# A change to a kernel

A Trainium2 kernel in Tile. Each change is traced through the code before it is run; then its result is given, and at the end why.

## The inputs

From the reference program:

~~~python
D_MODEL = 1024
BATCH = 1
SEQ = 256
DEPTH = 1
GRID_W = 64
CTX_LEN = 256
D_MIX = D_MODEL
D_POOL = D_MIX // 2
POOL_WINDOWS = (2, 4, 8, 16)
POOL_GW = D_POOL // len(POOL_WINDOWS)
D_ATTN = D_MIX - D_POOL
NA_HEADS = 8
NA_HEAD_DIM = D_ATTN // NA_HEADS
NA_KH_MAX = 8
NA_KW = 16
D_IN = D_POOL + 3 * D_ATTN
PEER_HEADS = 8
PEER_NKEYS = 128
PEER_N_EXPERTS = PEER_NKEYS * PEER_NKEYS
PEER_TOPK = 16
PEER_DKEY = 256
PEER_TOKEN_BLOCK = 128
N_MOD = 6
EPS = 1e-6
HG_HEADS = 8
HG_DK = 128
HG_DV = 128
HG_WIDTH = HG_HEADS * HG_DK
HG_VWIDTH = HG_HEADS * HG_DV
HG_CHUNK = 64
NSA_HEADS = 16
NSA_KV = 4
NSA_GROUP = NSA_HEADS // NSA_KV
NSA_DH = 64
NSA_WIDTH = NSA_HEADS * NSA_DH
NSA_KVW = NSA_KV * NSA_DH
CMP_LEN = 32
CMP_STRIDE = 16
CMP_HIDDEN = 256
SEL_BLOCK = 64
SEL_TOPK = 16
WINDOW = 512
Q_BLOCK = 64
ROPE_THETA = 500000.0
ROPE_DIM = NSA_DH // 4
D_FF = 4 * D_MODEL
PLE_DIM = 256
NEG = -1e30
N_IN = int(sum(IN_SIZES))
_drawn_inputs = setup_inputs
def setup_inputs(seed=0):
    out = dict(first_inputs(seed))
    for name, value in second_inputs(seed + 1).items():
        if name != "x":
            out[name + "_2"] = value
    return out
def setup_inputs(seed=0):
    import zlib
    import numpy as np
    out = dict(_drawn_inputs(seed))
    spreads = {}
    factors = {'ada_b': 3.403, 'norm1_g': 3.552, 'na_rpb': 8.0, 'cmp_pe_k_2': 8.0, 'norm2_g': 3.219}
    for name, (base, spread) in spreads.items():
        noise = np.random.default_rng([zlib.crc32(name.encode()), seed]).standard_normal(out[name].shape)
        drawn = base * np.exp(spread * noise) if base else spread * noise
        out[name] = jnp.asarray(drawn.astype(out[name].dtype))
    for name, factor in factors.items():
        out[name] = (out[name] * factor).astype(out[name].dtype)
    return out
~~~

## The kernel

This version passes the check below. Parts that the changes do not touch are left out, as marked.

~~~python
import math
from contextlib import ExitStack
import numpy as np
import concourse.bass as bass
import concourse.tile as tile
from concourse import mybir
from concourse.masks import make_identity
F32 = mybir.dt.float32
F32R = mybir.dt.float32r
BF16 = mybir.dt.bfloat16
U32 = mybir.dt.uint32
AF = mybir.ActivationFunctionType
ALU = mybir.AluOpType
AX = mybir.AxisListType
PSUM = bass.MemoryType.PSUM
EPS = 1e-6
NEG = -1e30
D = 1024
# ... lines 19 to 66 left out
def _layout(inputs):
    a = {k: np.asarray(v) for k, v in inputs.items()}
    I = _shape_constants()
    I["x"] = a["x"][0].reshape(2, 128, D)
    I["ctx"] = a["ctx"][0].reshape(2, 128, D)
# ... lines 72 to 74 left out
    I["ada_2"] = np.ascontiguousarray(a["ada_w"][0][:, 2048:].reshape(8, 128, 4, D).transpose(2, 0, 1, 3))
# ... lines 76 to 92 left out
    bias = np.where(inside[None], rpb[:, ro, co], np.float32(NEG))
    I["bias"] = np.ascontiguousarray(bias.reshape(8, 2, 128, T)).astype(np.float32)
# ... lines 95 to 99 left out
    I["final_g"] = a["final_g"].reshape(1, D)
# ... lines 101 to 133 left out
def _plan():
# ... lines 135 to 146 left out
    for h in range(8):
        if h == 4:
            p += [("w2_nq", 1, k) for k in range(4)]
        for i, w in enumerate(("w2_hq", "w2_hf")):
            p.append((w, h))
            if h < 2:
                p.append(("cw1_v", 2 * h + i))
# ... lines 154 to 159 left out
class Feed:
# ... lines 161 to 164 left out
    def fetch(self):
        while len(self.blocks) < min(len(self.keys), self.used + self.ahead):
# ... lines 167 to 169 left out
            self.blocks.append(w)
# ... lines 171 to 173 left out
    def next(self):
# ... lines 175 to 180 left out
class Engine:
# ... lines 182 to 191 left out
    def cost(self, op, out, args, kwargs):
# ... lines 193 to 201 left out
        at = sum(hasattr(x, "shape") for x in [kwargs.get("scale"), kwargs.get("bias"), *args[1:]])
# ... lines 203 to 215 left out
    def add(self, key):
        super().add(key)
        self.time[key] = self.net.done.get(self.net.who(), (0.0, ""))
class Net:
    def __init__(self, tc, I, out):
        self.tc, self.nc, self.I, self.out = tc, Engines(self, tc.nc), I, out
        self.plan = _plan()
        self.used = self.loaded = self.high = self.low = 0
        self.blocks = {}
        self.late = []
# ... lines 226 to 232 stand in the diff
        nc, tc = self.nc, self.tc
        self.es = es
        self.const = es.enter_context(tc.tile_pool(name="const", bufs=1))
        self.stream = es.enter_context(tc.tile_pool(name="stream", bufs=3))
        self.res = es.enter_context(tc.tile_pool(name="res", bufs=1))
        self.ident = self.const.tile([128, 128], F32, name="ident")
        make_identity(tc.nc, self.ident)
        self.identr = self.const.tile([128, 128], F32R, name="identr")
        tc.nc.scalar.activation(self.identr, self.ident, AF.Copy)
        self.nhalf = self.const.tile([128, 16], F32, name="nhalf")
# ... lines 243 to 248 left out
    def psum(self, es, name, npt=4, nacc=4):
        self.ps = es.enter_context(self.tc.tile_pool(name=name, bufs=4, space=PSUM, reuse_waits="tile"))
        self.npt, self.nacc, self.rings = npt, nacc, {}
    def acc(self, name):
        return self.ps.tile([128, 512], F32, name=name, tag="acc", bufs=self.nacc)
    def pt(self, name, hold=1):
        return self.ring(self.ps, [128, 512], name, "pt", self.npt, hold)
    def ring(self, pool, shape, name, tag, bufs, hold):
# ... lines 257 to 264 left out
        r.append((g, self.steps.get(g, 0) + 1 + hold))
        return pool.tile(shape, F32, name=name, tag=tag, bufs=bufs)
    def advance(self, g, force=False):
        self.running.append(g)
        self.steps.setdefault(g, 0)
        self.force.append(force)
        r = next(g, self)
# ... lines 272 to 283 left out
    def prepare(self, more=0, held=0):
# ... lines 285 to 298 left out
        while self.high < last(2 - held):
            wh = self.stream.tile([128, 1024], F32R, name="w_hi", tag="w_hi", bufs=3)
            self.running.append(("w", self.high))
            nc.scalar.activation(wh, self.blocks[self.high][0], AF.Copy)
            self.running.pop()
            self.blocks[self.high].append(wh)
# ... lines 305 to 307 left out
    def low_part(self, engine=None):
        w, wh = self.blocks[self.low]
        wl = self.stream.tile([128, 1024], F32R, name="w_lo", tag="w_lo", bufs=3)
        self.running.append(("w", self.low))
        if engine is None:
            there = self.done["w", self.low][0] + HOP
            by = lambda e, t: max(self.busy[e], there) + t
            engine = self.nc.gpsimd if by("pool", 2.3) < by("dve", 1.14) + self.offload else self.nc.vector
        engine.tensor_tensor(wl, w, wh.bitcast(F32), op=ALU.subtract)
        self.running.pop()
        self.blocks[self.low].append(wl)
# ... lines 319 to 330 left out
    def count(self, engine, cost):
        who = self.who()
        t, last = self.done.get(who, (0.0, engine))
        self.busy[engine] = max(self.busy[engine], t + (0.0 if last == engine else 0.33 if last == "pe" else HOP)) + cost
        self.done[who] = self.busy[engine], engine
# ... lines 336 to 339 left out
    def ready(self, *keys):
# ... lines 341 to 344 left out
        if not self.force[-1] and self.done[who][0] + HOP > self.busy["pe"] - self.margin:
# ... lines 346 to 352 left out
    def step(self, force=False):
        while self.wait and len(self.active) < self.depth:
            self.active.append(self.wait.pop(0))
        if not force and max(self.busy["dve"], self.busy["act"]) > self.busy["pe"] + self.backlog:
            return False
        self.active = [g for g in self.active if g not in self.ended]
        for g in list(self.active):
            if g in self.ended:
                continue
            if force or self.done[g][0] + HOP <= self.busy["pe"] - self.margin:
                if self.advance(g, force) != "blocked":
                    return True
        if force:
            assert self.wait, "nothing can go on"
            self.active.append(self.wait.pop(0))
# ... lines 368 to 373 left out
                self.step(True)
    def flush(self):
        late, self.late = self.late, []
        for f in late:
            self.running.append(f)
            self.done[f] = self.busy["pe"], "pe"
            f()
            self.running.pop()
    def apart(self, g):
        self.running.append(g)
# ... lines 384 to 390 stand in the diff
        if low():
            self.low_part()
        self.flush()
        while True:
            if low():
                self.low_part()
            if not self.step():
                break
    def split(self, hi, lo, x, scalar=False):
        if scalar:
# ... lines 401 to 403 left out
        self.nc.vector.tensor_tensor(lo, x, hi.bitcast(F32), op=ALU.subtract)
    def rstd(self, ss, n, name="rstd"):
        k = ss.shape[1]
        v = self.small.tile([128, k], F32, name="ms" + str(k), tag="ms" + str(k))
        self.nc.vector.tensor_scalar(v, ss, 1.0 / n, EPS, op0=ALU.mult, op1=ALU.add)
        r = self.small.tile([128, k], F32, name=name + str(k), tag="rstd" + str(k))
        self.nc.gpsimd.tensor_tensor(r, v, self.nhalf[:, :k], op=ALU.pow)
        return r
    def sumsq(self, pool, x, vector=False):
        nc = self.nc
        junk = pool.tile([128, D], F32, name="junk", tag="junk", bufs=1)[:, :x.shape[1]]
        ss = self.small.tile([128, 1], F32, name="ss", tag="ss")
# ... lines 416 to 420 left out
    def normed(self, pool, x, vector=True):
        nc = self.nc
        r = self.rstd(self.sumsq(pool, x), D)
        y = pool.tile([128, D], F32, name="normed", tag="normed", bufs=2)
# ... lines 425 to 429 left out
    def transposed(self, rows, k2):
        p = self.pt("tp")
        for s in range(2):
            kc = 2 * k2 + s
            for tt in range(2):
                self.nc.tensor.transpose(p[:, s * 256 + tt * 128:s * 256 + (tt + 1) * 128],
                                         rows[tt][:, kc * 128:(kc + 1) * 128], self.ident)
        return p
    def parts(self, hi, lo, p):
        self.nc.scalar.activation(hi, p, AF.Copy)
        self.nc.vector.tensor_tensor(lo, p, hi.bitcast(F32), op=ALU.subtract)
    def to_cols(self, pool, rows, hi, lo, scale=None, shift=None, k2s=range(4)):
        for k2 in k2s:
            p = self.transposed(rows, k2).rearrange("p (s t) -> p s t", s=2)
            kc = slice(2 * k2, 2 * k2 + 2)
# ... lines 445 to 447 left out
            if shift is None:
                list(self.scaled_parts(hi[:, kc], lo[:, kc], p, (2 * k2, 2 * k2 + 1), scale))
                continue
            xt = pool.tile([128, 2, T], F32, name="xt", tag="xt", bufs=2)
            for s in range(2):
                k = 2 * k2 + s
                self.nc.scalar.activation(xt[:, s], p[:, s], AF.Identity, scale=scale[:, k:k + 1], bias=shift[:, k:k + 1])
            self.split(hi[:, kc], lo[:, kc], xt)
    def scaled_parts(self, hi, lo, p, ks, scale):
# ... lines 457 to 459 left out
        for i, k in enumerate(ks):
            self.nc.vector.scalar_tensor_tensor(lo[:, i], p[:, i], scale[:, k:k + 1], hi.bitcast(F32)[:, i],
                                                op0=ALU.mult, op1=ALU.subtract)
    def to_cols_of(self, tt, rows, hi, lo, scale=None):
        nc = self.nc
        t = slice(tt * 128, tt * 128 + 128)
        for h in range(2):
            ks = slice(4 * h, 4 * h + 4)
            p = self.pt("tp").rearrange("p (i t) -> p i t", i=4)
            for i in range(4):
                kc = 4 * h + i
                nc.tensor.transpose(p[:, i], rows[:, kc * 128:(kc + 1) * 128], self.ident)
# ... lines 472 to 488 left out
    def gemm_rows(self, xh, xl, name, evac, at=(), nk2=4, tts=(0, 1), between=None, before=None, lead=None, last=False):
# ... lines 490 to 499 left out
        for k in ks:
# ... lines 501 to 503 left out
            if len(tts) > 2 and k[0] == nk2 - 1:
                for tt in tts:
                    for s in range(2):
                        product(k[0], s, tt, *ws[0][1:])
                    self.late.append(lambda tt=tt: evac(tt, accs[tt]))
# ... lines 509 to 514 left out
            else:
                for tt in tts:
# ... lines 517 to 525 left out
                    if k[-1] == nk2 - 1:
                        self.late.append(lambda tt=tt: evac(tt, accs[tt]))
            if between:
                between()
        if not last and len(tts) == 2:
            for tt in tts:
                self.late.append(lambda tt=tt: evac(tt, accs[tt]))
    def gemm_cols(self, xh, xl, name, at, n, evac):
# ... lines 534 to 540 left out
        self.late.append(lambda: evac(a))
# ... lines 542 to 545 left out
        nc.scalar.activation(th, cc, AF.Tanh, scale=0.5)
# ... lines 547 to 553 left out
    def mod_cols(self, pool, feed, c, out, beside=None):
        nc = self.nc
        acc = self.acc("mod")
        for k2 in range(4):
            w = feed.next()
# ... lines 559 to 564 left out
        def evac():
            r = pool.tile([128, 512], F32, name="modr", tag="gx", bufs=2)
            nc.scalar.activation(r, acc, AF.Copy)
            self.side(turn(r), first=True)
        def turn(r):
            p = self.pt("modt", 0)
            for i in range(4):
                nc.tensor.transpose(p[:, i * 128:(i + 1) * 128], r[:, i * 128:(i + 1) * 128], self.ident)
            nc.vector.tensor_tensor(out, p.rearrange("p (i m) -> p i m", m=128)[:, :, 0:128:64],
                                    self.adabc[:, 4 * c:4 * c + 4, None].to_broadcast([128, 4, 2]), op=ALU.add)
            self.marks.add(("mod", c))
            yield
        self.late.append(evac)
    def mod_beside(self, pool, feed, c, out):
        nc = self.nc
        a = pool.tile([128, 2, 512], F32, name="mbes", tag="ada")
        def turn():
            p = self.pt("mb", 0)
            for i in range(4):
                for v in range(2):
                    nc.tensor.matmul(p[:, 2 * i + v:2 * i + v + 1], a[:, v, i * 128:(i + 1) * 128], self.ones[:, :1],
                                     start=True, stop=True)
            nc.vector.tensor_tensor(out, p[:, :8].rearrange("p (i v) -> p i v", v=2),
                                    self.adabc[:, 4 * c:4 * c + 4, None].to_broadcast([128, 4, 2]), op=ALU.add)
            self.marks.add(("mod", c))
            yield
        def steps():
            for k2 in range(4):
                w = feed.next()
# ... lines 594 to 601 left out
                if k2 == 3:
                    self.side(turn())
# ... lines 604 to 606 left out
    def mod_steps(self, pool, feed, done, a=None):
# ... lines 608 to 610 left out
        if not given:
            if n > 1:
                self.until(("msum", n - 1))
            a = pool.tile([128, D], F32, name="msum", tag="msum", bufs=1)
        for kc in range(8):
            w = feed.next()
# ... lines 617 to 621 left out
            if kc == 7:
                if given:
                    self.late.append(lambda: done(a))
# ... lines 625 to 631 left out
    def mod_rows(self, dst, b, a):
        nc = self.nc
        for half in range(2):
            s = slice(half * 512, half * 512 + 512)
            p = self.pt("mr")
            nc.tensor.matmul(p, self.ones, a[:, s], start=True, stop=True)
            nc.vector.tensor_tensor(dst[half], p, b[half], op=ALU.add)
    def mod_col(self, out, chunk, a):
        nc = self.nc
        p = self.pt("mc")
# ... lines 642 to 644 left out
    def first(self):
        nc, I, tc = self.nc, self.I, self.tc
        self.hh = self.res.tile([128, 8, T], F32R, name="hh")
        self.hl = self.res.tile([128, 8, T], F32R, name="hl")
        self.g2 = self.res.tile([128, 8], F32, name="g2")
        with ExitStack() as es:
            self.psum(es, "ps1")
            self.small = es.enter_context(tc.tile_pool(name="small", bufs=4))
            pool = es.enter_context(tc.tile_pool(name="b1", bufs=1))
            self.modulation(pool)
            self.x = [self.res.tile([128, D], F32, name=f"x{t}") for t in range(2)]
            ctx = [pool.tile([128, D], F32, name=f"ctx{t}") for t in range(2)]
            n1 = self.load(pool, "n1", [128, 8], I["norm1"])
            n2 = self.load(pool, "n2", [128, 8], I["norm2"])
            big = pool.tile([128, 4, D], F32, name="ring", tag="khl")
            ring = [big[:, i] for i in range(4)]
            for t in ("mh", "ml"):
                r = pool.tile([128, 2, D], F32, name="ring2", tag=t)
                ring += [r[:, 0], r[:, 1]]
            keys = []
            for nt in MODS:
                for k in range(4):
                    keys.append(("ada_1", nt, k))
                    if (nt, k) in BESIDE:
                        keys.append(("ada_1", 1, BESIDE.index((nt, k))))
# ... lines 670 to 683 left out
            xn = [pool.tile([128, D], F32, name="normed", tag="normed", bufs=2) for _ in range(2)]
            def norms(rows, out):
                rs = [self.rstd(self.sumsq(pool, r), D) for r in rows]
# ... lines 687 to 690 left out
            def cols(h):
                c = slice(4 * h, 4 * h + 4)
# ... lines 693 to 695 left out
                for k2 in (2 * h, 2 * h + 1):
                    ps = [self.transposed(y, k2) for y in (xn, ctx)]
                    yield
                    xm = pool.tile([128, 2, 512], F32, name="xm", tag="pT", bufs=3)
                    for s in range(2):
                        kc = 2 * k2 + s
                        for i in range(2):
                            nc.scalar.activation(xm[:, s, i * T:(i + 1) * T], ps[i][:, s * T:(s + 1) * T], AF.Identity,
                                                 scale=s1[:, kc, i:i + 1], bias=sh1[:, kc, i:i + 1])
# ... lines 705 to 730 left out
            sh2 = self.sh2 = self.const.tile([128, 8], F32, name="sh2")
            sc2 = pool.tile([128, 8], F32, name="sc2")
            def rest(k2):
# ... lines 734 to 737 left out
                g1 = pool.tile([128, D], F32, name="g1", tag="ctx0")
                halved = lambda x: [x[:, :512], x[:, 512:]]
                gb = self.load(pool, "gb", [128, D], I["ada_b"][:, 2 * D:3 * D].to_broadcast([128, D]), tag="normed", bufs=2)
                feed = Feed(self, [("ada_2", c, k) for c in range(4) for k in range(8)],
                            lambda i: pool.tile([128, D], F32, name="w_ada", tag=("ctx1", "junk", "ada")[i % 3]), 2, nc.gpsimd)
                def mods():
                    yield from self.mod_steps(pool, feed, lambda a: self.mod_rows(halved(g1), halved(gb), a))
                    yield from self.mod_steps(pool, feed, lambda a: self.mod_col(sh2, 3, a))
# ... lines 746 to 752 left out
                self.tick, self.pause, self.next = step, 2.4, self.busy["pe"] + 2.4
# ... lines 754 to 760 left out
            px = pool.tile([128, 2, 512], F32, name="px", tag="normed", bufs=2)
            rows = pool.tile([128, 4, 2, 128], F32, name="rows", tag="normed", bufs=2)
# ... lines 763 to 766 left out
            self.keys0 = self.load(self.res, "keys0", [128, 2, 128], I["keys"][:, :2], nc.sync)
            bias, near = {}, {}
            def load_bias(h):
                for tt in range(2):
                    if h > 1:
                        self.until(("bias", h - 2, tt), lambda: near[h - 2, tt])
                    bias[h, tt] = self.load(pool, "bias", [128, T], I["bias"][h, tt], nc.sync, bufs=4)
            def pooled(g):
                p = self.pt("pool")
# ... lines 776 to 781 left out
                p = self.pt("pool2")
# ... lines 783 to 788 left out
            for b in range(4):
                if b == 3:
                    self.gemm_rows(xh, xl, "wi_pool", lambda tt, a: nc.scalar.activation(px[:, tt], a, AF.Copy))
                    self.flush()
                    self.side(*[pooled(g) for g in range(4)], first=True)
                for i in range(4 if b > 1 else 0):
                    k = 2 * b - 4 + i // 2, i % 2
                    self.until(("s", *k), lambda: near[k])
                qs = pool.tile([128, 2, T], F32R, name="qs", tag="qs", bufs=2)
                kh, kl = khl[:, b % 2, 0], khl[:, b % 2, 1]
                load_bias(2 * b)
                def ev_q(a, qs=qs):
                    nc.scalar.activation(qs[:, 0], a, AF.Copy, scale=0.125)
# ... lines 802 to 807 stand in the diff
                            near[k] = self.neighbours(pool, *k, qs, kh, kl, vr, rows[:, b], mh, ml, bias[k])
# ... lines 809 to 814 stand in the diff
            self.until(("msum", 1))
            s2 = self.s2 = self.const.tile([128, 8], F32, name="s2")
            for g in range(4):
                self.until(("pool", g))
            accs = [[self.acc("wo") for tt in range(2)] for n in range(2)]
            ss = [self.small.tile([128, 2], F32, name="ss2", tag="ss2") for tt in range(2)]
            def evac(n, tt):
                c = slice(n * 512, n * 512 + 512)
                t = pool.tile([128, 512], F32, name="gx", tag="gx", bufs=2)
                nc.vector.tensor_tensor(t, accs[n][tt], g1[:, c], op=ALU.mult)
                nc.vector.tensor_tensor(self.x[tt][:, c], self.x[tt][:, c], t, op=ALU.add)
            def square(n, tt):
                c = slice(n * 512, n * 512 + 512)
                t = pool.tile([128, 512], F32, name="sq", tag="gx", bufs=2)
                nc.scalar.activation(t, self.x[tt][:, c], AF.Square, accum_out=ss[tt][:, n:n + 1])
                if n == 1:
                    nc.vector.tensor_scalar(ss[tt][:, 0:1], ss[tt][:, 0:1], 1.0 / D, EPS, op0=ALU.mult, op1=ALU.add)
            def product(n, tt, k2, wh, wl):
                for s in range(2):
                    kc = 2 * k2 + s
                    c, w = slice(tt * 128, tt * 128 + 128), slice(s * 512, s * 512 + 512)
# ... lines 836 to 838 left out
            for k2 in range(3):
                for h in range(4 if k2 == 2 else 0):
                    self.until(("h", h))
                for n in range(2):
# ... lines 843 to 845 left out
                    if k2 == 2 and n == 0:
                        upto(3)
                        self.until(("msum", 3))
                        nc.vector.scalar_tensor_tensor(s2, sc2, 1.0, n2, op0=ALU.add, op1=ALU.mult)
            upto(4)
            self.tick = None
            self.drain()
            ws = [self.block("w_out", n, 3, held=n, more=-n) for n in range(2)]
            self.prepare(held=1)
            for n in range(2):
                product(n, 0, 3, *ws[n])
                evac(n, 0)
                square(n, 0)
# ... lines 859 to 879 stand in the diff
                    k = 4 * h + i
                    if engine is nc.vector:
                        nc.vector.tensor_scalar(xt[:, i], p[:, i], s2[:, k:k + 1], sh2[:, k:k + 1], op0=ALU.mult, op1=ALU.add)
                    else:
                        nc.scalar.activation(xt[:, i], p[:, i], AF.Identity, scale=s2[:, k:k + 1], bias=sh2[:, k:k + 1])
                return xt
            def both(tt, h, xt, high):
                c = slice(tt * 128, tt * 128 + 128)
                hi, lo = [a[:, 4 * h:4 * h + 4, c] for a in (self.hh, self.hl)]
                if high is nc.vector:
                    nc.vector.tensor_copy(hi, xt)
                else:
                    nc.scalar.activation(hi, xt, AF.Copy)
                return lambda: nc.vector.tensor_tensor(lo, xt, hi.bitcast(F32), op=ALU.subtract)
# ... lines 894 to 902 stand in the diff
            xt = shift(ps[1], 1, nc.vector)
            low()
            self.low_part(nc.vector)
            both(0, 1, xt, nc.vector)()
            scale(1)
            a = self.acc("q0")[:, :256]
            for h in range(2):
                wh, wl = self.block("wq0", h, held=1 + h, more=-h)
# ... lines 911 to 918 stand in the diff
            for i in range(2):
# ... lines 920 to 927 stand in the diff
        nc.scalar.activation(y[:, 512:], self.x[tt][:, 512:], AF.Copy, scale=self.r2[tt])
    def neighbours(self, pool, h, tt, qs, kh, kl, vr, rows, mh, ml, bias):
        nc = self.nc
        b, e = h // 2, h % 2
        s = self.pt("s")
        r, t = slice(64 * e, 64 * e + 64), slice(tt * 128, tt * 128 + 128)
        self.mm3(s, qs[r, 0, t], qs[r, 1, t], kh[r], kl[r], True, True)
        self.marks.add(("s", h, tt))
        yield
        nc.vector.tensor_tensor(s[:, :T], s[:, :T], bias, op=ALU.add)
        self.marks.add(("bias", h, tt))
        m = self.ring(self.small, [128, 1], "m", "m", 4, 0)
        nc.vector.tensor_reduce(m, s, axis=AX.X, op=ALU.max, negate=True)
        pr = self.ring(pool, [128, 512], "pr", "pr", 3, 1)
        z = self.ring(self.small, [128, 1], "z", "z", 4, 2)
        nc.scalar.activation(pr, s, AF.Exp, bias=m, accum_out=z)
        yield
        p = self.pt("prT", 0)
        for kb in range(4):
            nc.tensor.transpose(p[:, kb * 128:(kb + 1) * 128], pr[:, kb * 128:(kb + 1) * 128], self.ident)
# ... lines 948 to 950 left out
        o = self.pt("o")[:, :64]
        for kb in range(4):
            nc.tensor.matmul(o, pT[:, kb], vr[kb][:, h * 64:h * 64 + 64], start=kb == 0, stop=kb == 3)
        rz = self.ring(self.small, [128, 1], "rz", "rz", 4, 1)
# ... lines 955 to 958 left out
        if e and tt:
            yield from self.ready(*[("r", 2 * b + i, t) for i in range(2) for t in range(2)])
            p = self.pt("oT")[:, :T]
            for t in range(2):
                nc.tensor.transpose(p[:, t * 128:(t + 1) * 128], rows[:, t], self.ident)
# ... lines 964 to 967 left out
    def peer(self):
        nc, I, tc = self.nc, self.I, self.tc
        with ExitStack() as es:
# ... lines 971 to 983 left out
            def queries():
                for b in [*range(2, 16), 0, 1]:
                    if b % 2 == 0:
                        qT = pool.tile([128, 2, T], F32, name="qT", tag="qT", bufs=2)
                    wh, wl = self.block("wq", b)
                    a = self.acc("gc")[:, :T]
                    for kc in range(8):
                        self.mm3(a, wh[:, kc * 128:(kc + 1) * 128], wl[:, kc * 128:(kc + 1) * 128],
                                 self.hh[:, kc], self.hl[:, kc], kc == 0, kc == 7)
# ... lines 993 to 995 left out
                    nc.scalar.activation(qT[:, b % 2], a, AF.Copy)
# ... lines 997 to 999 left out
                    ps = {tt: self.pt("sc") for tt in ((0, 1) if b > 1 else (1,))}
                    for tt, p in ps.items():
                        score(p, lambda i: qT[:, i, tt * 128:(tt + 1) * 128], b - 1)
                    yield
                    for tt, p in ps.items():
# ... lines 1005 to 1014 left out
            def topk(tt, h):
# ... lines 1016 to 1029 left out
                def experts(a, n, m):
                    s, bits = slice(a, a + n), m.bit_length() - 1
# ... lines 1032 to 1079 left out
                nc.vector.tensor_scalar(g, tv, tv[:, 0:1], None, op0=ALU.subtract)
# ... lines 1081 to 1088 left out
            def advance(budget, upto):
                st["budget"] = min(st["budget"], 0.0) + budget
                while st["budget"] > 0 and st["head"] <= min(upto, 15) and heads[st["head"]] in st["scored"]:
                    if st["topk"] is None:
                        st["topk"] = topk(*heads[st["head"]])
                    c = next(st["topk"], None)
# ... lines 1095 to 1098 left out
            def gather(upto):
                while st["gathered"] < min(256, upto):
# ... lines 1101 to 1104 left out
                    rows[i] = pool.tile([128, 2 * D], F32, name="uv", tag="uv", bufs=NB)
# ... lines 1106 to 1108 left out
            def token_rows(tt):
                xr[tt] = self.ps.tile([128, D], F32, name="xr", tag="xr", bufs=1)
                for k in range(8):
                    for part in (self.hh, self.hl):
                        nc.tensor.matmul(xr[tt][:, k * 128:(k + 1) * 128], part[:, k, tt * 128:tt * 128 + 128], self.identr,
                                         start=part is self.hh, stop=part is self.hl)
            macs, va = [], {}
            def dot(i):
                a, ga, c = [pool.tile([128, 1], F32, name=n, tag=n, bufs=4) for n in ("dots", "ga", "c")]
                nc.vector.scalar_tensor_tensor(rows[i][:, :D], rows[i][:, :D], 1.0, xr[i // 128], op0=ALU.mult, op1=ALU.mult, accum_out=a)
# ... lines 1119 to 1121 left out
                nc.scalar.activation(d, self.ident, AF.Copy, scale=c)
                macs.append((i, d))
            def add_up(lag=1):
                while len(macs) > lag:
                    i, d = macs.pop(0)
                    tt, j = divmod(i, 128)
                    if j == 0:
                        va[tt] = [self.acc(f"va{n}") if tt else self.ps.tile([128, 512], F32, name=f"va{n}", tag=f"va{n}", bufs=1)
                                  for n in range(2)]
                    for n in range(2):
                        nc.tensor.matmul(va[tt][n], d, rows[i][:, D + n * 512:D + n * 512 + 512], start=j == 0, stop=j == 127)
                    del rows[i]
            g2 = []
            def gate(h):
                if not g2:
                    g2.append(pool.tile([128, D], F32, name="g2r", tag="g2r"))
                p = self.pt("g2")
                for k in range(4):
                    d = pool.tile([128, 128], F32, name="diag", tag="diag", bufs=6)
                    nc.scalar.activation(d, self.ident, AF.Copy, scale=self.g2[:, 4 * h + k:4 * h + k + 1])
                    nc.tensor.matmul(p[:, k * 128:(k + 1) * 128], self.ones, d, start=True, stop=True)
                yield
                nc.scalar.activation(g2[0][:, 512 * h:512 * h + 512], p, AF.Copy)
            def v_end(tt, n):
                c = slice(n * 512, n * 512 + 512)
                t = pool.tile([128, 512], F32, name="vg", tag="vg", bufs=1)
                nc.vector.tensor_tensor(t, va[tt][n], g2[0][:, c], op=ALU.mult)
# ... lines 1149 to 1162 stand in the diff
            while st["head"] < 1:
                advance(0.1, 0)
            cols = self.to_cols_of(0, self.x[0], self.hh, self.hl, self.fp)
            gates = [gate(h) for h in range(2)]
            after = {114 + 2 * i: lambda i=i: next(gates[i // 2], None) for i in range(4)}
            after |= {129: lambda: v_end(0, 0), 130: lambda: v_end(0, 1)}
            after |= {i: lambda: next(cols, None) for i in (132, 134, 136)}
            for i in range(256):
                while 16 * st["head"] < min(256, i + NB):
                    if heads[st["head"]] not in st["scored"]:
                        next(q)
                    advance(0.1, 15)
                gather(i + NB)
                if i == 128:
                    assert next(q, None) is None
# ... lines 1178 to 1180 left out
                for _ in range(2 if i < 8 else i % 8 < 7):
                    next(q, None)
# ... lines 1183 to 1187 left out
            t = max(self.busy.values())
            self.busy, self.ahead = dict.fromkeys(self.busy, t), None
# ... lines 1190 to 1193 left out
        nc.scalar.activation(out, x, AF.Tanh, scale=0.5)
        nc.vector.tensor_scalar(out, out, 0.5, 0.5, op0=ALU.mult, op1=ALU.add)
    def second(self):
        nc, tc, I = self.nc, self.tc, self.I
        self.small = self.es.enter_context(self.tc.tile_pool(name="small2", bufs=4, reuse_waits="tile"))
        self.marks = Marks(self)
        self.psum(self.es, "ps2")
        with ExitStack() as es:
# ... lines 1202 to 1209 left out
            with tc.tile_pool(name="nsa", bufs=1, reuse_waits="tile") as pool:
                fg = pool.tile([128, D], F32, name="fg", tag="nT", bufs=4)
                self.prepare(1)
                def lead():
                    nc.sync.dma_start(fg, I["final_g"].to_broadcast([128, D]))
                    list(self.to_cols_of(1, self.x[1], self.hh, self.hl, self.fp))
                    self.side(*[self.scales(pool, t, fg) for t in range(2)], *[self.scale_row(pool, t) for t in range(2)])
                compress = self.nsa_in(pool, lead)
                for h in range(8):
                    if h == 4:
                        self.queries(pool, 1)
                    self.gemm_cols(self.hh, self.hl, "w2_hq", h, T, lambda a, h=h: self.hgrn_q(pool, h, a))
                    next(compress, None)
                    self.gemm_cols(self.hh, self.hl, "w2_hf", h, T, lambda a, h=h: self.hgrn_f(pool, h, a))
                    next(compress, None)
                for n in range(2):
# ... lines 1226 to 1228 left out
                    self.gemm_rows(self.hh, self.hl, "w2_hi", ev, at=(n,))
# ... lines 1230 to 1232 left out
    def scales(self, pool, t, fg):
        nc = self.nc
        x = self.x[t]
        junk = pool.tile([128, D], F32, name="junk", tag="nT", bufs=4)
        s0, s1 = [self.small.tile([128, 1], F32, name=n, tag=n) for n in ("sc0", "sc1")]
        nc.scalar.activation(junk, x, AF.Square, accum_out=s0)
        r = self.rstd(s0, D)
# ... lines 1240 to 1245 left out
        u = self.rstd(s1, D)
# ... lines 1247 to 1251 left out
        nc.scalar.activation(x, x, AF.Copy, scale=r)
        self.marks.add(("R", t))
    def scale_row(self, pool, t):
# ... lines 1255 to 1257 left out
        nc.vector.tensor_scalar(d, self.ident, self.R[:, t:t + 1], None, op0=ALU.mult)
        yield
        p = self.pt("RT")
# ... lines 1261 to 1264 left out
    def hgrn_q(self, pool, h, a):
# ... lines 1266 to 1269 left out
        self.late.append(lambda: nc.vector.scalar_tensor_tensor(self.hq[:, h], self.hq[:, h], 1.0, z, op0=ALU.add, op1=ALU.mult))
    def hgrn_f(self, pool, h, a):
# ... lines 1272 to 1275 left out
        self.late.append(lambda: nc.vector.tensor_scalar(self.hf[:, h], self.hf[:, h], self.lc[:, h:h + 1],
                                                         self.lb[:, h:h + 1], op0=ALU.mult, op1=ALU.add))
    def rope_rows(self, pool, x, tt, n):
# ... lines 1279 to 1284 left out
        nc.vector.tensor_tensor(a, ts[0], ts[1], op=ALU.subtract)
        nc.vector.tensor_tensor(b, ts[2], ts[3], op=ALU.add)
    def nsa_in(self, pool, lead):
        nc, I = self.nc, self.I
        consts = []
        def const(name, shape, src):
            consts.append((pool.tile(shape, F32, name=name, tag=name), src))
# ... lines 1292 to 1302 left out
        def first():
# ... lines 1304 to 1306 left out
            nc.gpsimd.tensor_copy(self.identb, self.ident)
            lead()
        flat = {k: pool.tile([128, 16, 2, 64], F32R, name="flat" + k, tag="qT", bufs=2) for k in "kv"}
# ... lines 1310 to 1315 left out
        def kv0(tt, a):
# ... lines 1317 to 1320 left out
            def turn():
                for q in range(2):
                    p = self.pt("x2t")
                    for i in range(4):
                        nc.tensor.transpose(p[:, i * 128:(i + 1) * 128], r[:, 4 * q + i].rearrange("p a d -> p (a d)"),
                                            self.ident)
                    yield
                    pv = p.rearrange("p (g t) -> p g t", g=4)
                    x2 = X2["kv"[q]]
                    nc.scalar.activation(x2[:64, :, tt * 128:(tt + 1) * 128], pv[:64], AF.Copy)
                    if tt == 0:
                        nc.scalar.activation(x2[64:, :, 0:127], pv[64:, :, 1:], AF.Copy)
                    else:
                        nc.scalar.activation(x2[64:, :, 127:255], pv[64:], AF.Copy)
                self.marks.add(("x2", tt))
                if tt == 1:
                    yield from self.ready(("x2", 0))
                    for k in "kv":
                        yield
                        xv = X2[k].rearrange("p g (n r) -> p r g n", r=16)
                        f = pool.tile([128, 16, 4, 16], F32, name="flat", tag="nT", bufs=4)
                        nc.vector.memset(f[:, :, :, 15:], 0.0)
                        for c in range(2):
                            nc.vector.tensor_tensor(f[:, 8 * c:8 * c + 8, :, :15], xv[:, 0:16:2, :, c:c + 15],
                                                    pe[k][:, 8 * c:8 * c + 8, None, None].to_broadcast([128, 8, 4, 15]),
                                                    op=ALU.add)
                        yield
                        fv = f.rearrange("p c g n -> p c (g n)")
                        nc.scalar.activation(flat[k][:, :, 0], fv, AF.Copy)
                        nc.vector.tensor_tensor(flat[k][:, :, 1], fv, flat[k].bitcast(F32)[:, :, 0], op=ALU.subtract)
                        self.marks.add(("flat", k))
            self.side(turn())
        def kv_rot(br):
            def evac(tt, a):
# ... lines 1355 to 1360 left out
                def turn():
                    self.rope_rows(pool, r, tt, 4)
                    yield
                    rh = pool.tile([128, 4, 2, 64], F32R, name="krh", tag="nP1", bufs=3)
                    rl = pool.tile([128, 4, 2, 64], F32R, name="krl", tag="vbd", bufs=2)
                    self.split(rh, rl, r[:, :, None, :].to_broadcast([128, 4, 2, 64]))
                    for src, dst in ((rh, self.kh), (rl, self.kl)):
                        yield
                        p = self.pt("krt", 0)
                        for g in range(4):
                            nc.tensor.transpose(p[:, g * 128:(g + 1) * 128],
                                                src.bitcast(F32)[:, g].rearrange("p a d -> p (a d)"), self.ident)
                        nc.scalar.activation(dst[:, :, br, tt * 128:(tt + 1) * 128],
                                             p.rearrange("p (g t) -> p g t", g=4), AF.Copy)
                    self.marks.add(("k", br, tt))
                self.side(turn())
# ... lines 1377 to 1380 left out
        def compress(k):
            self.until(("flat", k))
            hp = self.acc("hid")[:, :256]
            for c4 in range(4):
                wh, wl = self.block("cw1_" + k, c4)
                for s in range(4):
                    c = 4 * c4 + s
                    w = slice(s * 256, s * 256 + 256)
# ... lines 1389 to 1393 left out
                if c4 == 3:
                    self.late.append(lambda: self.side(hidden(k, hp), first=True))
                yield
        def hidden(k, hp):
# ... lines 1398 to 1400 left out
            p = self.pt("hidT")
            for hb in range(2):
                nc.tensor.transpose(p[:, hb * 128:(hb + 1) * 128], r[:, hb * 128:(hb + 1) * 128], self.ident)
# ... lines 1404 to 1417 left out
            if k == "k":
                yield
                p = self.pt("kc")
# ... lines 1421 to 1427 left out
        def gates(a):
# ... lines 1429 to 1432 left out
            def turn():
                self.sigmoid(z, z)
                yield
                p = self.pt("gtt")
                for tt in range(2):
                    nc.tensor.transpose(p[:, tt * 128:(tt + 1) * 128], z[:, tt * 128:(tt + 1) * 128], self.ident)
                yield
                nc.scalar.activation(self.gt.rearrange("p t b h -> p t (b h)"),
                                     p.rearrange("p (t m) -> p t m", m=128)[:, :2, :48], AF.Copy)
                self.marks.add("gates")
            self.side(turn())
        self.hid = hid
        self.gemm_rows(self.hh, self.hl, "w2_kv", kv0, at=(0,), lead=first)
        self.gemm_rows(self.hh, self.hl, "w2_kv", kv_rot(0), at=(1,))
        self.gemm_rows(self.hh, self.hl, "w2_kv", kv_rot(1), at=(2,))
        self.gemm_cols(self.hh, self.hl, "w2_ng", None, T, gates)
        ck = compress("k")
        self.queries(pool, 0, between=lambda: next(ck))
        self.depth, self.margin, self.backlog, self.offload = SIDE_B
        return compress("v")
    def queries(self, pool, hf, between=None):
# ... lines 1454 to 1456 left out
        qT = pool.tile([128, 8, T], F32R, name="qT", tag="qT", bufs=2)
        def evac(tt, a):
            r = pool.tile([128, 8, 64], F32, name="qr", tag="qr", bufs=2)
            nc.scalar.activation(r, a.rearrange("p (h d) -> p h d", h=8), AF.Copy, scale=self.R8[:, tt:tt + 1])
            def turn():
                p = self.pt("qut", 0)
                for pr in range(4):
                    nc.tensor.transpose(p[:, pr * 128:(pr + 1) * 128],
                                        r[:, 2 * pr:2 * pr + 2].rearrange("p a d -> p (a d)"), self.ident)
                nc.scalar.activation(qTu[:, :, tt * 128:(tt + 1) * 128], p.rearrange("p (h t) -> p h t", h=4), AF.Copy)
                self.marks.add(("qu", hf, tt))
                yield
                self.rope_rows(pool, r, tt, 8)
                yield
                self.split(qs[tt][:, :, 0], qs[tt][:, :, 1], r)
                for q in range(2):
                    yield
                    p = self.pt("qst", 0)
                    for i in range(4):
                        nc.tensor.transpose(p[:, i * 128:(i + 1) * 128],
                                            qs[tt].bitcast(F32)[:, 4 * q + i].rearrange("p a d -> p (a d)"), self.ident)
                    nc.scalar.activation(qT[:, 4 * q:4 * q + 4, tt * 128:(tt + 1) * 128],
                                         p.rearrange("p (h t) -> p h t", h=4), AF.Copy)
                self.marks.add(("q", hf, tt))
            self.side(turn())
            if tt == 1:
# ... lines 1483 to 1487 left out
                for pr in range(4):
                    pTs = [pool.tile([128, 2, 2, T], F32, name="nT", tag="nT", bufs=4) for _ in range(2)]
                    for e in range(2):
                        for t in range(2):
                            self.side(self.head(pool, hf, pr, e, t, qT, pTs, vbd, pcT))
        self.gemm_rows(self.hh, self.hl, "w2_nq", evac, at=(hf,), between=between)
    def cmp_values(self, pool, hf, hid, vbd):
# ... lines 1495 to 1500 left out
        p = self.pt("vc")
# ... lines 1502 to 1508 left out
    def cmp_scores(self, pool, hf, tt, qTu, pcT):
        nc = self.nc
        yield from self.ready(("qu", hf, tt), ("cmp", "k"), "gates")
        p = self.pt("sc")
# ... lines 1513 to 1519 left out
        m = self.small.tile([128, 8], F32, name="cm", tag="cm")
        nc.vector.tensor_reduce(m, pc, axis=AX.X, op=ALU.max)
        nc.vector.tensor_tensor(pc, pc, m[:, :, None].to_broadcast([128, 8, 16]), op=ALU.subtract)
        nc.scalar.activation(pc, pc, AF.Exp)
        yield
        z = self.small.tile([128, 8], F32, name="cz", tag="cz")
# ... lines 1526 to 1531 left out
        p = self.pt("pct", 0)
        nc.tensor.transpose(p[:, :128], pc.rearrange("p h n -> p (h n)"), self.ident)
        nc.scalar.activation(pcT[:, tt * 128:(tt + 1) * 128], p[:, :128], AF.Copy)
        self.marks.add(("pc", hf, tt))
    def head(self, pool, hf, pr, e, tt, qT, pTs, vbd, pcT):
# ... lines 1537 to 1542 left out
        s = self.pt("s")[:, :2 * n]
        sv = s.rearrange("p (b s) -> p b s", b=2)
        q = qT[:, h, tt * 128:(tt + 1) * 128]
# ... lines 1546 to 1549 left out
        m = self.ring(self.small, [128, 2], "nm", "nm", 4, 0)
        nc.vector.tensor_reduce(m, sv, axis=AX.X, op=ALU.max, negate=True)
        z = self.ring(self.small, [128, 2], "nz", "nz", 4, 1)
        P = self.ring(pool, [128, 2, n], "nP", f"nP{tt}", 3, 2)
        for b in range(2):
            nc.scalar.activation(P[:, b], sv[:, b], AF.Exp, bias=m[:, b:b + 1], accum_out=z[:, b:b + 1])
# ... lines 1556 to 1561 left out
        p = self.pt("nPt", 0)
        for b in range(2):
            for sb in range(tt + 1):
                i = b * (tt + 1) + sb
                nc.tensor.transpose(p[:, i * 128:(i + 1) * 128], P[:, b, sb * 128:(sb + 1) * 128], self.ident)
# ... lines 1567 to 1573 left out
        o = self.pt("no")[:, :T]
# ... lines 1575 to 1583 left out
    def lower(self):
# ... lines 1585 to 1590 left out
        nc.vector.tensor_tensor(lg, lg, m[:, None, :].to_broadcast([128, 2, 8]), op=ALU.subtract)
# ... lines 1592 to 1598 left out
    def hgrn(self, pool, hb, lev, hg, ks, A2s):
        nc = self.nc
        hs = slice(2 * hb, 2 * hb + 2)
        f, q = self.hf[:, hs], self.hq[:, hs]
        k = ks[:, hb]
        nc.scalar.activation(k, f, AF.Copy, scale=-1.0, bias=1.0)
# ... lines 1605 to 1607 left out
        lo, hi = slice(0, 128), slice(128, 256)
        p = self.pt("hA")
        for i in range(2):
            for b in range(2):
                s = slice(b * 128, b * 128 + 128)
# ... lines 1613 to 1616 left out
        for L in range(1, 9):
# ... lines 1618 to 1633 left out
            p = self.pt("hA")
# ... lines 1635 to 1652 left out
        for tt in range(2):
            o = self.pt("ho")
# ... lines 1655 to 1662 left out
            ss = self.small.tile([128, 2], F32, name="hss", tag="hss")
# ... lines 1664 to 1674 left out
    def gained(self, pool, g, ss, rows, n, tt, a, eps=EPS, out=None):
        nc = self.nc
        c = [slice(i * 512, i * 512 + 512) for i in range(2)]
# ... lines 1678 to 1700 left out
    def sums(self, name):
        return [self.small.tile([128, 2], F32, name=name, tag=name) for tt in range(2)]
    def merge(self):
        nc, I = self.nc, self.I
        with self.tc.tile_pool(name="merge", bufs=1) as pool:
# ... lines 1706 to 1766 left out
    def mlp(self):
        nc, I = self.nc, self.I
        with self.tc.tile_pool(name="mlp", bufs=1) as pool:
# ... lines 1770 to 1850 left out
~~~

## The check

Each version is built for the chip and then run in the instruction-level simulator with its race detector on. The run must end, and the outputs must be finite and agree with the reference within bounds. A version can fail by a data race, a semaphore race, a deadlock, NaN or inf, wrong values, a read of memory that it has not written, or a refusal by the build. The simulator fills memory that was never written with NaN and refuses most reads of bytes that still belong to an earlier tile. Tile gives a tile its slot at its first write; tiles of one tag take their slots in the order in which the code first writes them, while other ready work may be reordered; a deadlock over slots is found when the kernel is built.

## Change 1, to the kernel above

~~~diff
--- before.py
+++ after.py
@@ -226,7 +226,7 @@
         self.busy, self.done, self.dma = dict(pe=0.0, dve=0.0, act=0.0, pool=0.0), {}, 0.0
         self.nsums = 0
         self.wait, self.active, self.marks, self.ahead = [], [], Marks(self), None
-        self.tick, self.pause, self.next = None, 0.0, 0.0
+        self.tick, self.pause, self.next, self.hold = None, 0.0, 0.0, False
         self.rings, self.running, self.steps, self.ended = {}, [], {}, set()
         self.depth, self.margin, self.backlog, self.offload, self.force = 4, 0.4, 2.5, -9.0, [False]
     def setup(self, es):
@@ -384,7 +384,7 @@
         next(g, None)
         self.running.pop()
     def pump(self):
-        if self.tick and self.busy["pe"] >= self.next:
+        if self.tick and not self.hold and self.busy["pe"] >= self.next:
             self.next = self.busy["pe"] + self.pause
             self.tick()
         low = lambda: self.low < min(self.used + 2, self.high) and self.done["w", self.low][0] + HOP <= self.busy["pe"]
@@ -802,6 +802,7 @@
                     nc.vector.scalar_tensor_tensor(qs[:, 1], a, 0.125, qs.bitcast(F32)[:, 0], op0=ALU.mult, op1=ALU.subtract)
                 def ev_k(a, qs=qs, kh=kh, kl=kl, b=b):
                     self.parts(kh, kl, a)
+                    self.hold = False
                     for e in range(2):
                         for tt in range(2):
                             k = 2 * b + e, tt
@@ -809,6 +810,7 @@
                             self.side(near[k])
                 self.gemm_cols(xh, xl, "wi_q", b, T, ev_q)
                 load_bias(2 * b + 1)
+                self.hold = True
                 self.gemm_cols(xh, xl, "wi_k", b, 512, ev_k)
             self.flush()
             upto(1)
@@ -859,21 +861,13 @@
             for n in range(2):
                 product(n, 1, 3, *ws[n])
             self.prepare(-1)
-            self.r2 = [self.small.tile([128, 1], F32, name="gr", tag="gr") for t in range(2)]
-            y = [pool.tile([128, D], F32, name="normed", tag="normed", bufs=2) for t in range(2)]
+            self.r2 = [self.res.tile([128, 1], F32, name=f"r2{t}") for t in range(2)]
+            y = pool.tile([128, D], F32, name="normed", tag="normed", bufs=2)
+            self.cols2 = s2, sh2
             def scale(tt):
                 v = self.small.tile([128, 1], F32, name="gv", tag="gv")
                 nc.vector.scalar_tensor_tensor(v, ss[tt][:, 1:2], 1.0 / D, ss[tt][:, 0:1], op0=ALU.mult, op1=ALU.add)
                 nc.gpsimd.tensor_tensor(self.r2[tt], v, self.nhalf[:, :1], op=ALU.pow)
-            def turn(tt):
-                ps = []
-                for h in range(2):
-                    p = self.pt("tp").rearrange("p (i t) -> p i t", i=4)
-                    for i in range(4):
-                        k = 4 * h + i
-                        nc.tensor.transpose(p[:, i], y[tt][:, k * 128:(k + 1) * 128], self.ident)
-                    ps.append(p)
-                return ps
             def shift(p, h, engine):
                 xt = pool.tile([128, 4, 128], F32, name="xt", tag="pr", bufs=3)
                 for i in range(4):
@@ -894,9 +888,9 @@
             scale(0)
             evac(0, 1)
             square(0, 1)
-            self.normed_by(y[0], 0)
+            self.normed_by(y, 0)
             evac(1, 1)
-            ps = turn(0)
+            ps = self.turn8(y)
             xt = shift(ps[0], 0, nc.scalar)
             low = both(0, 0, xt, nc.scalar)
             square(1, 1)
@@ -911,8 +905,6 @@
                 for i in range(4):
                     k, c = 4 * h + i, slice(i * 256, i * 256 + 256)
                     self.mm3(a, self.hh[:, k, :128], self.hl[:, k, :128], wh[:, c], wl[:, c], k == 0, k == 7)
-            self.normed_by(y[1], 1)
-            ps = turn(1)
             q = pool.tile([128, 256], F32, name="q0", tag="gx", bufs=2)
             nc.scalar.activation(q, a, AF.Copy)
             p = self.pt("q0t")
@@ -920,8 +912,15 @@
                 nc.tensor.transpose(p[:, i * 128:(i + 1) * 128], q[:, i * 128:(i + 1) * 128], self.ident)
             self.q0T = self.res.tile([128, 2, 128], F32, name="q0T")
             nc.scalar.activation(self.q0T, p[:, :256].rearrange("p (i t) -> p i t", i=2), AF.Copy)
-            for h in range(2):
-                both(1, h, shift(ps[h], h, nc.vector), nc.vector)()
+    def turn8(self, y):
+        ps = []
+        for h in range(2):
+            p = self.pt("tp").rearrange("p (i t) -> p i t", i=4)
+            for i in range(4):
+                k = 4 * h + i
+                self.nc.tensor.transpose(p[:, i], y[:, k * 128:(k + 1) * 128], self.ident)
+            ps.append(p)
+        return ps
     def normed_by(self, y, tt):
         nc = self.nc
         nc.vector.tensor_scalar(y[:, :512], self.x[tt][:, :512], self.r2[tt], None, op0=ALU.mult)
@@ -1149,14 +1148,29 @@
                 nc.vector.tensor_tensor(self.x[tt][:, c], self.x[tt][:, c], t, op=ALU.add)
             self.offload = -99.0
             self.ahead = pool, 6, self.loaded
+            s2, sh2 = self.cols2
             sc0 = self.res.tile([128, 256], F32, name="sc0")
             p = self.pt("sc")
             score(p, lambda i: self.q0T[:, i], 0, self.keys0)
             nc.scalar.activation(sc0, p[:, :256], AF.Copy)
             st["scored"].add((0, 0))
+            y = pool.tile([128, D], F32, name="y1", tag="g2r")
+            self.normed_by(y, 1)
+            ps = self.turn8(y)
+            xts = []
+            for h in range(2):
+                xt = pool.tile([128, 4, 128], F32, name="xt", tag=("vg", "qT")[h], bufs=1 + h)
+                for i in range(4):
+                    k = 4 * h + i
+                    nc.scalar.activation(xt[:, i], ps[h][:, i], AF.Identity, scale=s2[:, k:k + 1], bias=sh2[:, k:k + 1])
+                nc.scalar.activation(self.hh[:, 4 * h:4 * h + 4, 128:], xt, AF.Copy)
+                xts.append(xt)
             q = queries()
             while st["gathered"] < 8:
                 advance(0.1, 0)
+            for h in range(2):
+                c = slice(4 * h, 4 * h + 4)
+                nc.vector.tensor_tensor(self.hl[:, c, 128:], xts[h], self.hh.bitcast(F32)[:, c, 128:], op=ALU.subtract)
             token_rows(0)
             for _ in range(4):
                 next(q)
~~~

### Trace

1. The diff, hunk by hunk.
- `__init__`: adds `self.hold = False`.
- `pump`: the tick is skipped while `self.hold` is set.
- `ev_k`: clears `hold` after `self.parts(kh, kl, a)`.
- `b` loop: sets `hold` before the `wi_k` gemm.
- `self.r2` moves from `small` (tag `gr`) to `res` (`r20`, `r21`); `y` becomes one `normed` tile; `self.cols2 = s2, sh2`; local `turn` is removed.
- `normed_by(y, 0)` and `turn8(y)` replace the indexed forms.
- `normed_by(y[1], 1)` and `turn(1)` leave `first()`.
- `both(1, h, ...)` leaves `first()`; method `turn8` is added (tag `pt`).
- `peer`: new `y1` (tag `g2r`), two `pt` tiles, `xt` under tags `vg` (bufs 1) and `qT` (bufs 2), ScalarE writes to `hh[:, :, 128:]`.
- `peer`: VectorE writes to `hl[:, :, 128:]`, after `q = queries()` and the gather loop.

2. `hold`. For b = 0..3 it is set before `gemm_cols(... "wi_k" ...)`, which ends with `self.late.append(lambda: evac(a))`. `pump` calls `self.flush()` whatever `hold` is, so `ev_k(b)` runs by the next pump at the latest, or for b = 3 at the `self.flush()` after the loop. The flag is therefore clear before `upto(1)`. Can an `until(("msum", n))` starve? `self.until(("msum", 1))` comes after that flush and after `upto(1)`. The body of `step` (the tick) and `upto` is left out. The change moves trace order only.

3. Lifetime of the moved operands. `s2 = self.s2 = self.const.tile(...)` and `sh2 = self.sh2 = self.const.tile(...)` live in `const`, entered on the outer `es` in `setup`. `r2` is now in `res`, also outer. `r2[1]` is written by `scale(1)`, still printed in `first()` after `both(0, 1, xt, nc.vector)()`. `s2` is written at `k2 == 2 and n == 0`, `sh2` through `mod_col(sh2, 3, a)`. All are written before `peer` reads them. The two new names take distinct tags, 4 bytes each plus padding.

4. Single `normed` tile in `first()`. One allocation fewer on a two-slot tag; `y` is written by `normed_by(y, 0)` on both halves (VectorE `[:, :512]`, ScalarE `[:, 512:]`) and read by `turn8`. `turn8` is the old `turn` with `y` for `y[tt]`: h = 0 takes columns 0..511, h = 1 takes 512..1023. Removing tile 1's work drops two `pt` tiles and two `pr` tiles; `q0t` now has fewer live `pt` neighbours. The `q0` product reads `hh` and `hl` only at `[:, k, :128]`, written by `both(0, h, ...)`.

5. Is `x[1]` still the right value in `peer`? It is changed by `v_end(1, n)`, after the 256-token loop; `after` schedules only `v_end(0, ·)` at 129 and 130. `normed_by(y, 1)` comes earlier in trace order, so it reads the residual left by `evac(0, 1)` and `evac(1, 1)`.

6. Who reads `hh`/`hl` columns 128..255 first? `queries()` reads `self.hh[:, kc], self.hl[:, kc]` over all 256 columns. `q = queries()` only builds the generator; its body starts at the first `next(q)`. The loop `while st["gathered"] < 8: advance(0.1, 0)` runs `topk` for head 0, which is `(0, 0)` with scores in `sc0`; `advance` has no printed `next(q)`. The `hl` writes follow that loop and precede `token_rows(0)` (columns 0..127) and `for _ in range(4): next(q)`. So both halves are written, k = 0..3 at h = 0 and k = 4..7 at h = 1, before the first full-width read. `hh` high is written before `hl = xt - hh`, as `both` did.

7. Tag `g2r`, one slot assumed from the absent `bufs` (the pool line is left out). `y1` is `[128, 1024]` F32, the same shape as `g2r`. Its readers are the eight transposes, all traced at once. `g2r` is first written in `gate(0)` at i = 116. `y1` is released long before, and nothing it waits on depends on the gate.

8. Tag `vg`, `bufs=1 + 0 = 1`, matching `v_end`. `xt` is 4×128×4 = 2048 B per partition, equal to `[128, 512]` F32. Its last reader is the h = 0 subtract; the next `vg` tile is written at i = 129. No growth, no cycle.

9. Tag `qT`, `bufs=1 + 1 = 2`, matching `queries`. `xt` is 2048 B; `qT` is 2×256×4 = 2048 B. Write order: `xt` (slot A), `qT` for b = 2 (slot B), `qT` for b = 4 can take slot A. That needs the h = 1 subtract finished, which depends only on `xt` and `hh`. It is traced before any `next(q)`, so the release does not wait on a query. Does `topk` use `qT` or `vg` between write and subtract? The printed lines of `topk` do not; most of it is left out.

10. PSUM. Printed tags in `peer`: `xr` 2 banks, `va0` and `va1` 1 each, leaving 4 of 8 banks for `pt` and `acc`. `va[1]` holds two `acc` tiles at once, and `ps = {tt: self.pt("sc") ...}` holds two `pt` tiles at once, so the count resolves to 2 and 2. New sequence on `pt`: `sc` takes slot 0, `tp` h = 0 slot 1, `tp` h = 1 slot 0. `sc` is read by `nc.scalar.activation(sc0, p[:, :256], AF.Copy)`, traced before `turn8`, so slot 0 frees without help from later work. Both `tp` tiles are read by the four activations each that follow directly. No new tag, no added bank. `ring` records `(g, steps + 1 + hold)` per allocation; its waiting lines 257 to 264 are left out, so whether three main-line allocations on a ring of two block at trace time cannot be read. In the kernel before the change the main line of `first()` takes more than `npt = 4` `pt` tiles in a row (`turn(0)`, `turn(1)`, `q0t`), which indicates main-line entries do not block their own successor.

11. Bank contents. Each `tp` tile takes four 128-column fp32 transposes into one bank, nothing accumulating; the Trainium skill, "PSUM — Partial Sum Buffer", states that such packing is sound even when each one clears the bank's bits, since data stays. Readers are ScalarE only, and Tile orders them against the TensorE writes.

12. Operand legality. `activation(xt[:, i], ps[h][:, i], AF.Identity, scale=[128,1], bias=[128,1])` reads PSUM on ScalarE with SBUF pointers: legal. The copy into F32R `hh[:, 4h:4h+4, 128:]` has shape `[128, 4, 128]`, as `xt`. The subtract has two SBUF inputs, both from partition 0, so the same quadrant. GpSimd touches no PSUM. The arithmetic `p*s2 + sh2` is the ScalarE branch of `shift`.

13. Weighing. No printed line gives a read before a write, a slot cycle or extra space beyond the two small `r2` tags in `res`. The riskiest new access is `queries()` reading `hl[:, kc, 128:]`, closed by the subtract loop standing before the first `next(q)`; next is `xt` borrowing a `qT` slot, closed by the same loop. The open points are the unprinted `ring` wait, the tick under `hold`, and the tags inside `topk`. The forecast is that this version passes.

Verdict before the run: it passes the check (chance of passing: 77 in 100).

### Result

The version passed the check. It also gave the right result on a Trainium2 chip.

## Why change 1 passed

A near version deadlocked:

~~~text
DeadlockException: Deadlock detected!
  line 1861, in kernel: with tile.TileContext(nc) as tc:
~~~

From that version to this one:

~~~diff
--- before.py
+++ after.py
@@ -862,5 +862,5 @@
                 product(n, 1, 3, *ws[n])
             self.prepare(-1)
-            self.r2 = [self.small.tile([128, 1], F32, name="gr", tag="gr") for t in range(2)]
+            self.r2 = [self.res.tile([128, 1], F32, name=f"r2{t}") for t in range(2)]
             y = pool.tile([128, D], F32, name="normed", tag="normed", bufs=2)
             self.cols2 = s2, sh2
~~~

The change moves the second token tile's normalisation from `first()` into `peer()`, so `normed_by(y, 1)` now reads `self.r2[1]` after the `with ExitStack() as es` of `first()` has closed. The pool `small` was entered on that inner stack; `res` was entered on the outer `es` in `setup`. The line `self.r2 = [self.res.tile([128, 1], F32, name=f"r2{t}") for t in range(2)]` keeps the value alive.

The rule comes from the two runs, which differ in that one line: a tile must sit in a pool that outlives its last reader, at least where that reader first writes a tile in a later pool whose space waits for the closed one. The near version left `r2` in `small` and got `DeadlockException: Deadlock detected!` at `with tile.TileContext(nc) as tc:`, so no program existed and nothing reached a chip.

The message names no pair. The likely cycle: `small`'s space is not free until `normed_by(y, 1)` has read `r2[1]`; that instruction first writes `y1` (tag `g2r`) in `peer`'s pool, whose space likely waits for the closed pools of `first()`. In the earlier passing kernel the same `small` line was safe because `self.normed_by(y[1], 1)` stood inside that scope.

`s2` and `sh2` cross the same boundary and live in `const`. The subtract loop standing before the first `next(q)` fills `hl[:, :, 128:]` and frees the borrowed `qT` slot; moving it later was not run.

The trace in hindsight. The forecast was right. Step 3 decided it, placing `r2` in outer `res`, though step 13 ranked the `hl` read as riskier; the near deadlock points at `r2`. Step 9 holds: the subtract that frees slot A for the `qT` of b = 4 stands before the first printed `next(q)`. Step 7's "first written in `gate(0)` at i = 116" also recounts correctly (114 + 2·1). Step 10's 2 and 2 split and its `ring` inference, step 7's single slot and step 2's tick rested on left-out lines; the passing check and the chip run show that none of these, nor the `topk` tags, caused a fault, without confirming the assumed counts.

To carry over. When a read is moved out of the scope that wrote the value, check every operand it carries along, small `[128, 1]` scalars included, against the stack its pool was entered on; here a tile left in the inner pool deadlocked the build.
